# A change to a kernel

A Trainium2 kernel in raw Bass. Each change is traced through the code before it is run; then its result is given, and at the end why.

## The inputs

From the reference program:

~~~python
D_MODEL = 1024
BATCH = 1
SEQ = 512
DEPTH = 2
HEAD_DIM = 64
H_A = D_MODEL // HEAD_DIM
KV_A = 4
G_A = H_A // KV_A
WINDOW_A = 128
BLOCK_A = 128
H_B = D_MODEL // HEAD_DIM
DILATED_GROUPS = ((128, 1), (512, 4), (2048, 16))
N_GROUPS_B = len(DILATED_GROUPS)
BLOCK_B = 64
D_FF = -(-8 * D_MODEL // (3 * 256)) * 256
RMS_EPS = 1e-6
NEG = -1e30
DEPTH_2 = 1
CTX_LEN = 256
GRID_W = 64
H_M = 8
D_HM = 64
W_M = H_M * D_HM
H_R = 8
D_HR = 64
W_R = H_R * D_HR
MIX_W = W_M + W_R
W_LORA = 64
A_LORA = 64
G_LORA = 128
CONV_K = 3
CONV_CH = 2 * W_M + 3 * W_R
SECTION_WIDTHS = (W_M, W_M, W_R, W_R, W_R, W_M, W_M, 4 * H_M, W_LORA, W_LORA, A_LORA, G_LORA)
IN_COLS = sum(SECTION_WIDTHS)
SPLIT_POINTS = tuple(int(v) for v in np.cumsum(SECTION_WIDTHS)[:-1])
CHUNK = 64
N_GROUPS = 4
E_PER_GROUP = 8
N_EXPERTS = N_GROUPS * E_PER_GROUP
TOP_K_IN_GROUP = 2
D_EXPERT = 512
MOE_BLOCK = 256
ALPHA = (2.0 * DEPTH_2) ** 0.25
BETA = (8.0 * DEPTH_2) ** -0.25
DECAY_SCALE = math.exp(-0.5)
def setup_inputs(seed=0):
    out = dict(first_inputs(seed))
    for name, value in second_inputs(seed + 1).items():
        if name != "x":
            out[name + "_2"] = value
    return out
def setup_inputs(seed=0):
    import zlib
    import numpy as np
    out = dict(_drawn_inputs(seed))
    spreads = {}
    factors = {'norm_mix': 3.337,
     'sink_a': 21.344,
     'ctx_2': 3.955,
     'c_ctx_2': 3.542,
     'm_bias_i_2': 14.157,
     'm_bias_f_2': 2.698,
     'm_norm_w_2': 4.641,
     'r_kk_2': 138.409,
     'r_ka_2': 3.158,
     'r_norm_w_2': 4.119,
     'r_norm_b_2': 19.394,
     'ln2_b_2': 2.823,
     'rt_g_b_2': 19.681,
     'rt_e_b_2': 14.563}
    for name, (base, spread) in spreads.items():
        noise = np.random.default_rng([zlib.crc32(name.encode()), seed]).standard_normal(out[name].shape)
        drawn = base * np.exp(spread * noise) if base else spread * noise
        out[name] = jnp.asarray(drawn.astype(out[name].dtype))
    for name, factor in factors.items():
        out[name] = (out[name] * factor).astype(out[name].dtype)
    return out
~~~

## The kernel

This version passes the check below. Parts that the changes do not touch are left out, as marked.

~~~python
from contextlib import ExitStack
import numpy as np
import concourse.bass as bass
from concourse import mybir
F32 = mybir.dt.float32
F32R = mybir.dt.float32r
U32 = mybir.dt.uint32
ALU = mybir.AluOpType
ACT = mybir.ActivationFunctionType
AX = mybir.AxisListType
P = 128
D = 1024
DC = D // P
# ... lines 14 to 19 left out
BLOCKS = 16
UNIT = BLOCKS * P
RING = 4
EPS = 1e-6
FAR = 1e33
U_QKV_A = 12 * DC // BLOCKS
# ... lines 26 to 30 left out
class Weights:
# ... lines 32 to 39 left out
    def write_hi(self, act, j, i):
        n = self.at + i
        act.wait_ge(self.loaded[n % RING], 16 * (j + (n // RING + 1)))
        if n >= 2:
            act.wait_ge(self.used, j * RING + (n - 1))
        act.copy(self.hi[n % 2][:, :], self.ring[n % RING][:, :]).then_inc(self.hi_ready, 1)
    def write_lo(self, pool, j, i):
        n = self.at + i
        pool.wait_ge(self.hi_ready, j * RING + (self.split_at(n) + 1))
        pool.tensor_tensor(self.lo[n % RING][:, :], self.ring[n % RING][:, :],
                           self.hi[n % 2][:, :].bitcast(F32), ALU.subtract).then_inc(self.lo_ready, 1)
# ... lines 51 to 59 left out
    def load(self, sp, n):
        sp.dma_start(self.ring[n % RING][:, :], self.stream[n]).then_inc(self.loaded[n % RING], 16)
    def feed(self, sp, units, ahead=RING, first=0):
# ... lines 63 to 77 left out
def over(eng, count, step, body, least=2):
    whole = count // step if count // step >= least else 0
    if whole:
        with eng.Fori(0, whole) as j:
# ... lines 82 to 89 left out
class Core:
    def __init__(self, nc):
        self.nc, self.retired = nc, []
    def semaphores(self, name, names):
        fresh = [self.nc.alloc_semaphore(f"{name}_{n}") for n in names]
        if self.retired:
            self.nc.clear_and_free_semaphores(self.retired)
        self.retired = fresh
        return fresh
class Normed:
    NAMES = ("h_hi_ready", "h_lo_ready", "summed", "mean_ready", "root_ready", "rstd_ready", "turned", "columns_ready")
    def __init__(self, ctx, nc, c, x, h, gain, name, columns=0, fresh=False):
        self.c, self.x, self.h, self.gain, self.columns, self.fresh = c, x, h, gain, columns, fresh
        self.squares = ctx.enter_context(nc.sbuf_tensor(f"{name}_squares", [P, 2, T], F32)) if fresh else None
    def names(self):
        return self.NAMES + (Squares.NAMES if self.fresh else ())
    def use(self, semaphores):
        n = len(self.NAMES)
        (self.h_hi_ready, self.h_lo_ready, self.summed, self.mean_ready, self.root_ready, self.rstd_ready, self.turned,
         self.columns_ready) = semaphores[:n]
        if self.fresh:
            self.sq = Squares(self.c, self.x, self.squares, semaphores[n:n + 2])
        return semaphores[len(self.names()):]
# ... lines 113 to 145 stand in the diff
    def tensor(self, pe):
        if self.fresh:
            pe.wait_ge(self.sq.added, DC)
        pe.matmul(self.c.bank[5], self.c.ones[:, :], self.c.squares[:, :], start=True, stop=True).then_inc(self.summed, 1)
    def turn(self, pe):
        pe.wait_ge(self.rstd_ready, 1)
        for n in range(self.columns):
            for t in range(TT):
                tokens = self.c.rstd[:, t * P:(t + 1) * P] if n == 0 else self.c.rstd[:, :].rearrange("p (i r) -> p r i", r=4)[:, t, :]
                m = pe.transpose(self.c.bank[6 + n][:, t * P:(t + 1) * P], tokens, self.c.ident[:, :])
        m.then_inc(self.turned, 1)
class Squares:
    NAMES = ("squared", "added_up")
# ... lines 159 to 161 left out
    def square(self, act, k):
        if k >= 2:
            act.wait_ge(self.added, k - 1)
        act.activation(self.tmp[:, k % 2, :], self.x[:, k, :], ACT.Square).then_inc(self.squared, 1)
    def add(self, dve, k):
        dve.wait_ge(self.squared, k + 1)
        total = self.c.squares[:, :]
        if k == 0:
            dve.tensor_copy(total, self.tmp[:, 0, :]).then_inc(self.added, 1)
        else:
            dve.wait_ge(self.added, k)
            dve.tensor_tensor(total, total, self.tmp[:, k % 2, :], ALU.add).then_inc(self.added, 1)
def ffn_stage(nc, c, w, h, x, gain, name, next_gain=None, ahead=1):
    with ExitStack() as ctx:
        def sb(n, shape, dt=F32):
            return ctx.enter_context(nc.sbuf_tensor(f"{name}_{n}", shape, dt))
        hidden = sb("hidden_hi", [P, FC, T], F32R), sb("hidden_lo", [P, FC, T], F32R)
        silu, whole = sb("silu", [P, 2, T]), sb("whole", [P, 2, T])
        normed, squares_of = Normed(ctx, nc, c, x, h, gain, name), sb("squares", [P, 2, T])
        zsum = sb("zsum", [P, T]) if next_gain is not None else None
        squares, added_up, gated, up_ready, z_added, sums_done, *rest = c.semaphores(
            name, ("squared", "added_up", "gated", "up_ready", "z_added", "sums_done") + normed.names() + ("gate_done", "silu_ready", "whole_ready", "hidden_hi_ready",
                   "hidden_ready", "down_done", "added"))
        sq = Squares(c, x, squares_of, (squares, added_up))
        gate_done, silu_ready, whole_ready, hidden_hi_ready, hidden_ready, down_done, added = normed.use(rest)
        bank = c.bank
        units = U_GATE_UP + U_DOWN
        with nc.Block() as block:
# ... lines 190 to 193 left out
            def _(pool):
                over(pool, units - w.split + ahead, RING, lambda j, i: w.write_lo(pool, j, w.split + i))
            @block.tensor
            def _(pe):
                def gate_up(first, j, i):
# ... lines 199 to 201 left out
                    for half in range(2):
                        for k in range(DC):
                            b = (half * DC + k) * P
                            if first + i == 0 and half == 0:
                                pe.wait_ge(normed.h_lo_ready, k + 1)
# ... lines 207 to 209 left out
                normed.tensor(pe)
# ... lines 211 to 213 left out
                pe.wait_ge(normed.mean_ready, 1)
# ... lines 215 to 230 left out
                if next_gain is not None:
                    pe.wait_ge(z_added, DC)
                    pe.matmul(bank[7], c.ones[:, :], zsum[:, :], start=True, stop=True).then_inc(sums_done, 1)
                    pe.wait_ge(sq.added, DC)
                    pe.matmul(bank[6], c.ones[:, :], c.squares[:, :], start=True, stop=True).then_inc(sums_done, 1)
            @block.scalar
            def _(act):
                for k in range(DC):
                    normed.scalar(act, k)
                w.write_hi(act, 0, 1)
                normed.root(act)
                def one(j, i):
                    act.wait_ge(gated, j * RING + (i + 1))
                    act.activation(silu[:, i % 2, :], silu[:, i % 2, :], ACT.Silu).then_inc(silu_ready, 1)
                    w.write_hi(act, j, i + 2)
# ... lines 246 to 249 left out
                for m_ in range(DC):
                    until = min(units + ahead, FC + (FC * (m_ + 1) - 1) // BLOCKS + 2)
                    for n in range(at, until):
                        w.write_hi(act, 0, n)
                    at = until
                    act.wait_ge(added, m_ + 1)
                    sq.square(act, m_)
            @block.vector
            def _(dve):
                normed.vector(dve)
# ... lines 260 to 271 left out
                for m_ in range(DC):
# ... lines 273 to 277 left out
                    if next_gain is not None:
                        col = c.cols[:, next_gain + m_:next_gain + m_ + 1]
                        dve.wait_ge(added, m_ + 1)
                        if m_ == 0:
                            dve.tensor_scalar(zsum[:, :], x[:, 0, :], col, None, ALU.mult).then_inc(z_added, 1)
# ... lines 283 to 290 left out
class ContextNorm:
    NAMES = ("ctx_summed", "ctx_mean_ready", "ctx_centered", "ctx_squared", "ctx_square_summed", "ctx_var_ready", "ctx_root_ready",
# ... lines 293 to 332 left out
    def square(self, act):
        for k in range(DC):
            act.wait_ge(self.centered, k + 1)
            act.activation(self.squares[:, k, :], self.src[:, k, :], ACT.Square).then_inc(self.squared, 1)
# ... lines 337 to 349 left out
def out_stage(nc, c, w, o, parts, x, name, kept=None, context=None):
    BANKS = 7 if context else 8
    with ExitStack() as ctx:
        chunk_done, added, o_hi_ready, o_ready, x_back, squared, added_up, *more = c.semaphores(
            name, ("chunk_done", "added", "o_hi_ready", "o_ready", "x_back", "squared", "added_up") + (ContextNorm.NAMES if context else ()))
        sq = Squares(c, x, ctx.enter_context(nc.sbuf_tensor(f"{name}_squares", [P, 2, T], F32)), (squared, added_up))
        bank = c.bank
        if context:
            context.use(more)
        with nc.Block() as block:
# ... lines 360 to 372 left out
            def _(pool):
                for n in range(w.split, U_OUT + 1):
                    w.write_lo(pool, 0, n)
            @block.scalar
            def _(act):
                for k in range(DC):
                    act.copy(parts[0][:, k, :], o[:, k, :]).then_inc(o_hi_ready, 1)
                w.write_hi(act, 0, 1)
                if context:
                    context.square(act)
                w.write_hi(act, 0, 2)
                w.write_hi(act, 0, 3)
                for m_ in range(DC):
# ... lines 386 to 389 left out
                    if m_ == 4:
                        w.write_hi(act, 0, U_OUT)
                    act.wait_ge(added, m_ + 1)
                    sq.square(act, m_)
# ... lines 394 to 412 left out
            def _(dve):
# ... lines 414 to 420 left out
                for m_ in range(DC):
# ... lines 422 to 426 left out
                    if m_ >= 1:
                        sq.add(dve, m_ - 1)
# ... lines 429 to 432 left out
                sq.add(dve, DC - 1)
    w.end(U_OUT, 1)
def project_a_stage(nc, c, w, h, x, gain, q, k_, v, scale, constants):
    KVC = 2
    bank = c.bank
    with ExitStack() as ctx:
        normed = Normed(ctx, nc, c, x, h, gain, "proj_a", columns=1, fresh=True)
        fresh = c.semaphores("proj_a", normed.names() + ("chunk_done", "copied", "v_done", "v_copied", "scale_loaded",
                                                        "constants_loaded"))
        chunk_done, copied, v_done, v_copied, scale_loaded, constants_loaded = normed.use(fresh)
        with nc.Block() as block:
            @block.sync
            def _(sp):
                sp.dma_start(scale[0], scale[1]).then_inc(scale_loaded, 16)
                for to, of in constants:
                    sp.dma_start(to, of).then_inc(constants_loaded, 16)
                w.feed(sp, U_QKV_A)
# ... lines 450 to 465 stand in the diff
                    for k in range(DC):
                        if m_ == 0:
                            pe.wait_ge(normed.h_lo_ready, k + 1)
                        b = (m_ % 2 * DC + k) * P
                        m = product(pe, bank[m_ % 4][:, :], [part[:, b:b + P] for part in unit], [part[:, k, :] for part in h],
                                    k == 0, k == DC - 1)
                    m.then_inc((chunk_done, w.used)[m_ % 2], 1)
                unit = w.parts(pe, 0, U_QKV_A - 1)
                pe.wait_ge(normed.columns_ready, 1)
                for t in range(TT):
                    for k in range(DC):
                        m = product(pe, bank[4 + t][:, 0:2 * P], [part[:, k, t * P:(t + 1) * P] for part in h],
                                    [part[:, 2 * k * P:2 * (k + 1) * P] for part in unit], k == 0, k == DC - 1)
                    m.then_inc(v_done if t < TT - 1 else w.used, 1)
# ... lines 480 to 497 stand in the diff
                        dve.wait_ge(w.used, w.at + m_ // 2 + 1)
                    if m_ < DC:
                        dve.scalar_tensor_tensor(out=q[:, m_, :], in0=bank[m_ % 4][:, :], scalar=scale[0][:, m_:m_ + 1], in1=c.rstd[:, :],
                                                 op0=ALU.mult, op1=ALU.mult).then_inc(copied, 1)
                    else:
                        dve.tensor_tensor(k_[:, m_ - DC, :], bank[m_ % 4][:, :], c.rstd[:, :], ALU.mult).then_inc(copied, 1)
                for t in range(TT):
                    if t < TT - 1:
                        dve.wait_ge(v_done, t + 1)
                    else:
                        dve.wait_ge(w.used, w.at + U_QKV_A)
                    dve.tensor_scalar(v[:, t, :], bank[4 + t][:, 0:2 * P], c.rstd_columns[:, 0, t:t + 1], None, ALU.mult).then_inc(v_copied, 1)
    w.end(U_QKV_A)
ADA_TILES = 4
ADA_WIDE = P // ADA_TILES
class Modulation:
    NAMES = ("cleared", "spread_ready", "pick_ready", "rows_turned", "strips_added", "mod_ready", "mod1_ready")
    def __init__(self, ctx, nc, c, w, cond, bias, mod, mod1):
        def sb(n, shape):
            return ctx.enter_context(nc.sbuf_tensor(f"ada_{n}", shape, F32))
# ... lines 518 to 545 left out
    def prepare(self, dve):
        dve.memset(self.spread[:, :, :], 0.0).then_inc(self.cleared, 1)
        dve.tensor_reduce(self.pick[:, :], self.c.ident[:, :].rearrange("p (n q) -> p q n", q=ADA_WIDE), AX.X, ALU.add).then_inc(self.pick_ready, 1)
# ... lines 549 to 561 left out
def attention_stage(nc, c, w, items, name, sink, project=None, modulation=None):
# ... lines 563 to 568 left out
    with ExitStack() as ctx:
        def sb(n, shape):
            return ctx.enter_context(nc.sbuf_tensor(f"{name}_{n}", shape, F32))
# ... lines 572 to 574 left out
        (scores_done, biased, negtop_ready, sink_shifted, prob_ready, sunk_ready, total_ready, rden_ready, prob_scaled,
         turned, probT_ready, out_done, out_copied, pair_chunk_done, pair_chunk_copied, *more) = c.semaphores(name, (
             "scores_done", "biased", "negtop_ready", "sink_shifted", "prob_ready", "sunk_ready", "total_ready",
             "rden_ready", "prob_scaled", "turned", "probT_ready", "out_done", "out_copied", "pair_chunk_done",
# ... lines 579 to 599 left out
        with nc.Block() as block:
# ... lines 601 to 608 left out
            if project:
                @block.gpsimd
                def _(pool):
                    for n in range(w.split, project.units + 1):
                        w.write_lo(pool, 0, n)
            if modulation:
                @block.gpsimd
                def _(pool):
                    w.write_lo(pool, 0, U_ADA)
            @block.tensor
            def _(pe):
# ... lines 620 to 629 left out
                def transposes(i, half):
# ... lines 631 to 637 left out
                    m.then_inc(turned, 1)
# ... lines 639 to 679 left out
            def _(dve):
# ... lines 681 to 700 left out
                for i in range(N + LAG + 1):
                    if i < N:
                        it = items[i]
                        dve.wait_ge(scores_done, i + 1)
                        if i >= SB:
                            dve.wait_ge(turned, 2 * (i - SB) + 2)
# ... lines 707 to 728 left out
            def _(act):
# ... lines 730 to 733 left out
                for i in range(N + LAG):
# ... lines 735 to 748 left out
                    if i >= LAG:
# ... lines 750 to 752 left out
                        for half in HALVES:
                            act.wait_ge(turned, 2 * (i - LAG) + half + 1)
# ... lines 755 to 773 left out
def attention_b_items(qk, v, dist, o):
    items = []
    for m in range(DC):
        heads = [2 * m, 2 * m + 1]
        rows = [slice(half * DH, (half + 1) * DH) for half in range(2)]
        cols = [slice(h * DH, (h + 1) * DH) for h in heads]
# ... lines 780 to 790 left out
class ProjectB:
# ... lines 792 to 794 left out
    def copy(self, eng, w, pair, j, done, copied):
        n = pair * self.chunks + j
        if n % 2 == 0:
            eng.wait_ge(done, n // 2 + 1)
        else:
            eng.wait_ge(w.used, w.at + n // 2 + 1)
# ... lines 801 to 804 left out
        if j % 2 == 0:
            eng.scalar_tensor_tensor(out=dst, in0=src, scalar=self.scale[:, pair:pair + 1], in1=rstd, op0=ALU.mult, op1=ALU.mult).then_inc(copied, 1)
        else:
            eng.tensor_tensor(dst, src, rstd, ALU.mult).then_inc(copied, 1)
def values_b_stage(nc, c, w, h, x, gain, v, dist, constants):
    with ExitStack() as ctx:
        normed = Normed(ctx, nc, c, x, h, gain, "v_b", columns=2)
        whole_dist = ctx.enter_context(nc.sbuf_tensor("whole_dist", [P, TT, T + 2 * P], F32))
        copied_act, copied_dve, dist_loaded, dist_ready, constants_loaded = normed.use(c.semaphores(
            "v_b", normed.names() + ("copied_act", "copied_dve", "dist_loaded", "dist_ready", "constants_loaded")))
        def columns(n, t):
            return c.rstd_columns[:, min(n // 2, 1), t:t + 1]
        with nc.Block() as block:
# ... lines 818 to 829 left out
            def _(pe):
                normed.tensor(pe)
                for n in range(6):
                    g = n // 2
                    if n == 1:
                        normed.turn(pe)
                        pe.wait_ge(normed.columns_ready, 2)
# ... lines 837 to 839 left out
                    for k in range(DC):
                        if k % 4 == 0:
                            unit = w.parts(pe, 0, 2 * n + k // 4)
                        if n == 0:
                            pe.wait_ge(normed.h_lo_ready, k + 1)
# ... lines 845 to 852 left out
            def _(act):
# ... lines 854 to 857 left out
                for n in range(6):
# ... lines 859 to 861 left out
                    if n == 0:
                        act.wait_ge(normed.columns_ready, 2)
                    act.wait_ge(w.used, w.at + 2 * n + 2)
                    for t in range(2):
                        act.activation(v[:, n // 2, t, n % 2 * T:(n % 2 + 1) * T], c.bank[n % 2 * 4 + t][:, :], ACT.Copy,
                                       scale=columns(n, t)).then_inc(copied_act, 1)
# ... lines 868 to 881 left out
NH = 8
CTX = 256
TA = CTX + T
# ... lines 885 to 887 left out
CONV_CHUNKS = 5 * MC
# ... lines 889 to 902 left out
class Entry:
    NAMES = ("zeroed", "mean_ready", "floor_ready", "power_ready", "power_root_ready", "x_scale_ready", "centered", "squared", "square_summed",
# ... lines 905 to 907 left out
        self.z, self.sq = room[:, 0:DC, :], room[:, DC:DC + 2, :]
# ... lines 909 to 914 left out
    def load(self, sp):
        for to, of in self.loads:
            sp.dma_start(to, of).then_inc(self.loaded, 16)
# ... lines 918 to 923 left out
    def tensor(self, pe):
        for k in range(DC):
            pe.wait_ge(self.squared, k + 1)
            pe.matmul(self.c.bank[4], self.c.ones[:, :], self.sq[:, k % 2, :], start=(k == 0), stop=(k == DC - 1)).then_inc(self.square_summed, 1)
    def scalar(self, act):
        for k in range(DC):
# ... lines 930 to 932 left out
            act.activation(self.sq[:, k % 2, :], self.z[:, k, :], ACT.Square).then_inc(self.squared, 1)
# ... lines 934 to 942 left out
    def vector(self, dve):
        c = self.c
        dve.tensor_scalar(self.mean, c.bank[7], 1.0 / D, None, ALU.mult).then_inc(self.mean_ready, 1)
        dve.wait_ge(self.mean_ready, 1)
        for k in range(DC):
            dve.scalar_tensor_tensor(out=self.z[:, k, :], in0=self.x[:, k, :], scalar=self.gain(k), in1=self.mean, op0=ALU.mult,
                                     op1=ALU.subtract).then_inc(self.centered, 1)
        dve.tensor_scalar(self.floor, c.bank[6], LN_EPS / D, LN_EPS * EPS, ALU.mult, ALU.add).then_inc(self.floor_ready, 1)
        dve.tensor_scalar(self.x_scale, c.bank[6], 1.0 / D, EPS, ALU.mult, ALU.add).then_inc(self.power_ready, 1)
        for grid, seq in self.pads:
            dve.memset(grid[:, :, :], 0.0).then_inc(self.zeroed, 1)
            dve.memset(seq[:, :], 0.0).then_inc(self.zeroed, 1)
        dve.wait_ge(self.floor_ready, 1)
        dve.wait_ge(self.square_summed, DC)
        dve.scalar_tensor_tensor(out=self.z_scale, in0=c.bank[4], scalar=1.0 / D, in1=self.floor, op0=ALU.mult, op1=ALU.add).then_inc(self.var_ready, 1)
        dve.wait_ge(self.var_root_ready, 1)
        dve.reciprocal(self.z_scale, self.z_scale).then_inc(self.scale_ready, 1)
        dve.wait_ge(self.scale_ready, 1)
        dve.wait_ge(self.centered, DC)
        def low(k):
            dve.wait_ge(self.h_hi_ready, k + 1)
            dve.tensor_tensor(self.h[1][k][:, CTX:TA], self.z[:, k, :], self.h[0][k][:, CTX:TA].bitcast(F32), ALU.subtract).then_inc(self.h_lo_ready, 1)
        for k in range(DC):
            dve.tensor_tensor(self.z[:, k, :], self.z[:, k, :], self.z_scale, ALU.mult).then_inc(self.scaled, 1)
            if k >= 2:
                low(k - 2)
        low(DC - 2)
        low(DC - 1)
        dve.wait_ge(self.power_root_ready, 1)
        dve.reciprocal(self.x_scale, self.x_scale).then_inc(self.x_scale_ready, 1)
        dve.wait_ge(self.x_scale_ready, 1)
        for k in range(DC):
            dve.scalar_tensor_tensor(out=self.x[:, k, :], in0=self.x[:, k, :], scalar=self.gain(k), in1=self.x_scale, op0=ALU.mult,
                                     op1=ALU.mult).then_inc(self.x_ready, 1)
# ... lines 977 to 979 left out
def chain_of(eng, sem):
    count = [0]
    def step(ins, wait=True):
        ins.then_inc(sem, 1)
        count[0] += 1
        if wait:
            eng.wait_ge(sem, count[0])
# ... lines 987 to 989 left out
class Gates:
# ... lines 991 to 997 left out
    def use(self, semaphores):
        (self.dve_step, self.neg_ready, self.exp_ready, self.ln_ready, self.pre_ready, self.post_ready, self.turned, self.cleared) = semaphores
    def vector(self, dve):
        R = slice(0, GR)
        u, g, small = self.u, self.g, self.small
        low, m, b, reset = (x[R, :] for x in (self.low, self.m, self.b, self.reset))
        def tiles(x):
            return x.rearrange("p (j t) -> p j t", t=P)
        step = chain_of(dve, self.dve_step)
        dve.memset(g.bm[:, :], 0.0).then_inc(self.cleared, 1)
        dve.memset(g.inter[:, :], 0.0).then_inc(self.cleared, 1)
        dve.wait_ge(self.cleared, 2)
        step(dve.memset(reset, 1.0))
        step(dve.memset(self.reset[0:32, 0:TA:P], 0.0))
        step(dve.memset(self.reset[32:GR, P - 1:TA:P], 0.0))
        step(dve.tensor_scalar(low, u.lf[R, :], 0.0, None, ALU.min))
        dve.scalar_tensor_tensor(out=b, in0=low, scalar=2.0, in1=u.lf[R, :], op0=ALU.mult, op1=ALU.subtract).then_inc(self.neg_ready, 1)
        dve.wait_ge(self.ln_ready, 1)
        step(dve.tensor_tensor(low, low, b, ALU.subtract))
        for side, rev in ((slice(0, 32), False), (slice(32, GR), True)):
            if not rev:
                step(dve.tensor_tensor_scan(self.m[side, :], self.low[side, :], u.li[side, :], 0.0, ALU.add, ALU.max))
                step(dve.tensor_tensor_scan(self.b[side, :], self.reset[side, :], self.low[side, :], 0.0, ALU.mult, ALU.add))
            else:
                for lo, hi, init in ((0, CTX, 0.0), (CTX, TA, self.m[side, 0:1])):
                    def back(x):
                        return x[side, lo:hi][:, ::-1]
                    step(dve.tensor_tensor_scan(back(self.m), back(self.low), back(u.li), init, ALU.add, ALU.max))
                    step(dve.tensor_tensor_scan(back(self.b), back(self.reset), back(self.low), 0.0, ALU.mult, ALU.add))
        step(dve.tensor_tensor(low, u.li[R, :], b, ALU.subtract))
        step(dve.tensor_tensor(b, b, m, ALU.subtract))
        step(dve.memset(small[:, :, :], 0.0))
        for d in range(2):
            side = slice(SIDE[d], SIDE[d] + 8)
            end = 0 if d else P - 1
            step(dve.tensor_copy(small[side, 1, :], g.bm[side, end:TA:P]))
            for before, tile in zip(ORDER[d], ORDER[d][1:]):
                at = before * P + end
                step(dve.tensor_copy(small[side, 0, tile:tile + 1], self.m[side, at:at + 1]))
        step(dve.tensor_tensor(tiles(g.inter[R, :]), tiles(b), small[:, 0, :].unsqueeze(2).broadcast_to([GR, TAT, P]), ALU.add))
        step(dve.tensor_tensor(tiles(reset), tiles(low), small[:, 1, :].unsqueeze(2).broadcast_to([GR, TAT, P]), ALU.add))
        dve.tensor_scalar(m, m, -1.0, None, ALU.mult).then_inc(self.pre_ready, 1)
# ... lines 1040 to 1049 left out
    def tensor(self, pe, c):
        pe.wait_ge(self.post_ready, 3)
        pe.wait_ge(self.pre_ready, 1)
        for n in range(3 * TAT):
            a, t = n // TAT, n % TAT
            pe.matmul(c.bank[6 + n // 9][:, n % 9 * GR:(n % 9 + 1) * GR], self.g.rows[a][0:GR, t * P:(t + 1) * P],
                      c.ident[0:GR, 0:GR], start=True, stop=True).then_inc(self.turned, 1)
def project_in_stage(nc, c, w, h, u, pads, entry, gates, constants):
# ... lines 1058 to 1070 left out
    def complete(eng, n):
        if ends[n]:
            eng.wait_ge(w.used, w.at + chunk_of[n] // 2 + 1)
        else:
            eng.wait_ge(chunk_done, sum(not e for e in ends[:n + 1]))
# ... lines 1076 to 1079 left out
    with nc.Block() as block:
# ... lines 1081 to 1170 left out
        def _(dve):
            entry.vector(dve)
            for m in range(CONV_CHUNKS):
# ... lines 1174 to 1178 left out
                def weight(dy, dx):
                    col = COLS["conv"] + (3 * dy + dx) * CONV_CHUNKS + m
# ... lines 1181 to 1206 left out
def gates_stage(nc, c, u, g, constants):
    cols_copied, spread, spread_copied, constants_loaded = c.semaphores("gates", ("cols_copied", "spread", "spread_copied", "constants_loaded"))
    with nc.Block() as block:
# ... lines 1210 to 1226 left out
        def _(dve):
            dve.tensor_copy(g.cols[:, 0:9, :], c.bank[6][:, 0:9 * GR].rearrange("p (n r) -> p n r", r=GR)).then_inc(cols_copied, 1)
            dve.tensor_copy(g.cols[:, 9:18, :], c.bank[7][:, 0:9 * GR].rearrange("p (n r) -> p n r", r=GR)).then_inc(cols_copied, 1)
# ... lines 1230 to 1236 left out
def mlstm_stage(nc, c, u, g, hsum):
    with ExitStack() as ctx:
        def sb(n, shape):
            return ctx.enter_context(nc.sbuf_tensor(f"ml_{n}", shape, F32))
# ... lines 1241 to 1399 left out
def rwkv_prepare_stage(nc, c, u, r, f):
    N = 2 * MC
    RB = 2
    with ExitStack() as ctx:
        def sb(n, shape):
            return ctx.enter_context(nc.sbuf_tensor(f"rp_{n}", shape, F32))
# ... lines 1406 to 1414 left out
        sq = early[:, 0:2 * TA].rearrange("p (i t) -> p i t", t=TA)
# ... lines 1416 to 1427 left out
        col = lambda name, m: c.cols[:, COLS[name] + m:COLS[name] + m + 1]
# ... lines 1429 to 1677 left out
def rwkv_stage(nc, c, r, f, masks, hsum, mixed, mo, room):
    with ExitStack() as ctx:
        def sb(n, shape, dt=F32):
            return ctx.enter_context(nc.sbuf_tensor(f"rw_{n}", shape, dt))
# ... lines 1682 to 1691 left out
        sq, st = base[0][:, :, :].rearrange("p h e -> p (h e)"), sb("st", [P, TT, 4, NH])
# ... lines 1693 to 1695 left out
        fresh = c.semaphores("rw", [f"{n}{d}" for n in names for d in both] + ["norm_step", "var_ready", "root_ready", "normed", "turned", "mixed", "masks_loaded",
# ... lines 1697 to 1701 left out
        norm_step, var_ready, root_ready, normed, turned, mixed_ready, masks_loaded, x_taken = fresh[2 * len(names):]
# ... lines 1703 to 2106 left out
class HeadNorm:
    NAMES = ("hn_heads_ready", "hn_summed", "hn_centered", "hn_squared", "hn_square_summed", "hn_var_ready", "hn_root_ready", "hn_rstd_ready",
             "hn_gain_ready", "hn_spread", "hn_shift_ready", "hn_scaled", "hn_gained", "hn_mixed_ready", "x_back")
    EARLY = 5
    def __init__(self, ctx, nc, c, mixed, g, bonus):
        self.c, self.g, self.bonus = c, g, bonus
        self.y = [mixed[:, MC + m, :] for m in range(MC)]
        self.sq, self.gain = (ctx.enter_context(nc.sbuf_tensor(f"hn_{n}", [P, MC, T], F32)) for n in ("sq", "gain"))
        self.rstd = ctx.enter_context(nc.sbuf_tensor("hn_rstd", [P, T], F32))
        self.heads = ctx.enter_context(nc.sbuf_tensor("hn_heads", [P, MC, P], F32))
# ... lines 2117 to 2121 left out
    def col(self, name, m):
# ... lines 2123 to 2138 left out
    def vector(self, dve):
        c = self.c
        for m in range(MC):
            dve.wait_ge(self.summed, m + 1)
            dve.scalar_tensor_tensor(out=self.y[m], in0=c.bank[6 + m % 2], scalar=-1.0 / DH, in1=self.y[m], op0=ALU.mult, op1=ALU.add).then_inc(self.centered, 1)
        dve.tensor_copy(self.heads.rearrange("p m (a q) -> p (m a) q", a=2),
                        c.ident[:, 0:P:16].unsqueeze(2).broadcast_to([P, 2 * MC, DH])).then_inc(self.heads_ready, 1)
        dve.wait_ge(self.square_summed, MC)
        dve.tensor_scalar(self.rstd[:, :], c.bank[5], 1.0 / DH, GN_EPS, ALU.mult, ALU.add).then_inc(self.var_ready, 1)
        for m in range(MC - 2):
            self.shift(dve, m)
        dve.wait_ge(self.root_ready, 1)
        dve.reciprocal(self.rstd[:, :], self.rstd[:, :]).then_inc(self.rstd_ready, 1)
        for m in range(MC - 2, MC):
            self.shift(dve, m)
        dve.wait_ge(self.centered, MC)
        for m in range(MC):
            dve.wait_ge(self.spread, m + 1)
            dve.tensor_tensor(self.y[m], self.y[m], c.bank[6 + m % 2], ALU.mult).then_inc(self.scaled, 1)
            dve.wait_ge(self.scaled, m + 1)
            dve.wait_ge(self.gain_ready, m + 1)
            dve.tensor_tensor(self.y[m], self.y[m], self.gain[:, m, :], ALU.mult).then_inc(self.gained, 1)
            dve.wait_ge(self.gained, m + 1)
            dve.wait_ge(self.shift_ready, m + 1)
            dve.tensor_tensor(self.y[m], self.y[m], self.bonus[:, m, :], ALU.add).then_inc(self.mixed_ready, 1)
# ... lines 2164 to 2166 left out
    def scalar(self, act):
        for m in range(MC):
            act.wait_ge(self.centered, m + 1)
            act.activation(self.sq[:, m, :], self.y[m], ACT.Square).then_inc(self.squared, 1)
        act.wait_ge(self.var_ready, 1)
        act.activation(self.rstd[:, :], self.rstd[:, :], ACT.Sqrt).then_inc(self.root_ready, 1)
        for m in range(MC):
            act.activation(self.gain[:, m, :], self.g[:, m, :], ACT.Copy, scale=self.col("r_norm_w", m)).then_inc(self.gain_ready, 1)
class Norm:
    NAMES = ("summed", "centered", "squared", "square_summed", "var_ready", "root_ready", "rstd_ready", "scaled", "placed")
# ... lines 2177 to 2201 left out
    def vector(self, dve):
        dve.wait_ge(self.summed, DC)
        for k in range(DC):
            dve.scalar_tensor_tensor(out=self.mid[:, k, :], in0=self.sums, scalar=-1.0 / D, in1=self.src[:, k, :], op0=ALU.mult,
                                     op1=ALU.add).then_inc(self.centered, 1)
        dve.wait_ge(self.square_summed, DC)
        dve.tensor_scalar(self.rstd, self.squares, 1.0 / D, LN_EPS, ALU.mult, ALU.add).then_inc(self.var_ready, 1)
        dve.wait_ge(self.root_ready, 1)
        dve.reciprocal(self.rstd, self.rstd).then_inc(self.rstd_ready, 1)
        dve.wait_ge(self.rstd_ready, 1)
        dve.wait_ge(self.centered, DC)
        for k in range(DC):
            dve.tensor_tensor(self.mid[:, k, :], self.mid[:, k, :], self.rstd, ALU.mult).then_inc(self.scaled, 1)
NOBODY = 1 << 20
def route_stage(nc, c, w, o, x, kept, g, bonus, gate, first, second, h, consts, loads, route, tokens):
    NR = E_GROUPS + EXPERTS
    rt, rt_bias, iota, earlier, pairs = consts
    with ExitStack() as ctx:
        def sb(n, shape, dt=F32):
            return ctx.enter_context(nc.sbuf_tensor(f"rt_{n}", shape, dt))
# ... lines 2222 to 2231 left out
        fresh = c.semaphores("route", [f"first_{n}" for n in Norm.NAMES] + [f"second_{n}" for n in Norm.NAMES] + list(HeadNorm.NAMES) + [
# ... lines 2233 to 2236 left out
        before, total = c.bank[0][:, 0:TT * EXPERTS], c.bank[0][:, 256:256 + EXPERTS]
        logits, small, SLOTS_AT = c.bank[4][0:NR, :], c.bank[5][:, 0:TT * NR], c.bank[1][:, 0:2 * P]
        TURN = c.wide[1], c.wide[3]
        with nc.Block() as block:
# ... lines 2241 to 2253 left out
            def _(pe):
# ... lines 2255 to 2296 left out
                for t in range(TT):
# ... lines 2298 to 2301 left out
                    mm.then_inc(turned, 1)
# ... lines 2303 to 2402 left out
            def _(act):
# ... lines 2404 to 2411 left out
                for t in range(TT):
# ... lines 2413 to 2415 left out
                    act.wait_ge(turned, t + 1)
# ... lines 2417 to 2422 left out
def experts_stage(nc, c, w, route, tokens, pair_rows):
    ALL = U_EXPERT * EXPERTS
    base = w.at
    with ExitStack() as ctx:
        def sb(n, shape, dt=F32):
            return ctx.enter_context(nc.sbuf_tensor(f"ex_{n}", shape, dt))
# ... lines 2429 to 2633 left out
def tail_stage(nc, c, route, pair_rows, x, gate, scale, shift, out):
    with ExitStack() as ctx:
        def sb(n, shape):
            return ctx.enter_context(nc.sbuf_tensor(f"tail_{n}", shape, F32))
        both, squares, rstd = sb("both", [P, TT, 2, D]), sb("squares", [P, 2, T]), sb("rstd", [P, T])
        norm = Norm(c, x, x, x, scale, shift, c.bank[0], c.bank[1], squares, rstd[:, :])
        fresh = norm.use(c.semaphores("tail", [f"norm_{n}" for n in Norm.NAMES] + [f"loaded{t}" for t in range(TT)] + [
            "grown", "scaled", "summed", "turned", "added", "stored"]))
        loaded, (grown, scaled, summed, turned, added, stored) = fresh[:TT], fresh[TT:]
        with nc.Block() as block:
# ... lines 2644 to 2658 left out
            def _(dve):
# ... lines 2660 to 2665 left out
                for k in range(DC):
                    dve.wait_ge(turned, k + 1)
# ... lines 2668 to 2672 left out
            def _(pe):
                for t in range(TT):
                    pe.wait_ge(summed, t + 1)
                    for k in range(DC):
                        mm = pe.transpose(c.bank[k][:, t * P:(t + 1) * P], both[:, t, 0, k * P:(k + 1) * P], c.ident[:, :])
                        if t == TT - 1:
                            mm.then_inc(turned, 1)
# ... lines 2680 to 2684 left out
def load_stage(nc, pairs, name):
    done = nc.alloc_semaphore(name)
# ... lines 2687 to 2694 left out
def second_block(nc, c, w, a, x, mod, mod1, ctx_parts, out, upto, dump):
    with ExitStack() as block_ctx:
        def sb(n, shape, dt=F32):
            return block_ctx.enter_context(nc.sbuf_tensor(n, shape, dt))
        c.same = sb("same", [P, P])
        col = lambda name: (lambda k: c.cols[:, COLS[name] + k:COLS[name] + k + 1])
# ... lines 2701 to 2709 left out
        with ExitStack() as mixer_ctx:
            def sm(n, shape, dt=F32):
                return mixer_ctx.enter_context(nc.sbuf_tensor(n, shape, dt))
# ... lines 2713 to 2725 left out
            with ExitStack() as in_ctx:
                def si(n, shape, dt=F32):
                    return in_ctx.enter_context(nc.sbuf_tensor(n, shape, dt))
# ... lines 2729 to 2731 left out
                with ExitStack() as m_ctx:
                    def smm(n, shape, dt=F32):
                        return m_ctx.enter_context(nc.sbuf_tensor(n, shape, dt))
# ... lines 2735 to 2739 left out
                    with ExitStack() as p_ctx:
                        def sp_(n, shape, dt=F32):
                            return p_ctx.enter_context(nc.sbuf_tensor(n, shape, dt))
# ... lines 2743 to 2762 left out
                    g.cols = smm("gate_cols", [P, 3 * TAT, GR])
# ... lines 2764 to 2774 left out
            with ExitStack() as r_ctx:
                masks = Bag()
                masks.pair = r_ctx.enter_context(nc.sbuf_tensor("pair_mask", [P, 2, 4 * P], F32))
                masks.level = r_ctx.enter_context(nc.sbuf_tensor("level_mask", [P, 2, LEVELS - 1, DH], U32))
                masks.ident = r_ctx.enter_context(nc.sbuf_tensor("half_ident", [P, DH], F32))
                masks.loads = [(masks.ident[:, :], a["half_ident"]), (masks.level[:, :, :, :], a["level_mask"]), (masks.pair[:, :, :], a["pair_mask"])]
# ... lines 2781 to 2786 left out
            first = Norm(c, x, x, x, col("ln1_g"), col("ln1_b"), c.bank[0], c.bank[1], squares, rstd[:, 0, :])
# ... lines 2788 to 2794 left out
        tail_stage(nc, c, route, pair_rows, x, at(5), col("ln2_g"), col("ln2_b"), out)
COLS = {}
def columns(names):
# ... lines 2798 to 2802 left out
N_COLS = columns([("norm_mix0", DC), ("norm_mix1", DC), ("norm_ffn0", DC), ("norm_ffn1", DC), ("norm_final", DC),
                  ("conv", 9 * CONV_CHUNKS), ("r_w0", 2 * MC), ("r_a0", MC), ("r_kk", MC), ("r_ka", MC), ("r_bonus", MC),
                  ("m_norm_w", MC), ("r_norm_w", MC), ("r_norm_b", MC), ("ln1_g", DC), ("ln1_b", DC), ("ln2_g", DC), ("ln2_b", DC)])
def first_block(nc, c, w, a, x, mod, mod1, ctx_parts, upto, dump):
    with ExitStack() as first:
        h = tuple(first.enter_context(nc.sbuf_tensor(n, [P, DC, T], F32R)) for n in ("h_hi", "h_lo"))
        w.hi = [first.enter_context(nc.sbuf_tensor(f"unit_hi{i}", [P, UNIT], F32R)) for i in range(2)]
        c.rstd, c.squares = (first.enter_context(nc.sbuf_tensor(n, [P, T], F32)) for n in ("rstd", "squares"))
        c.rstd_columns = first.enter_context(nc.sbuf_tensor("rstd_columns", [P, 2, TT], F32))
        with ExitStack() as layer:
            def sl(n, shape):
                return layer.enter_context(nc.sbuf_tensor(n, shape, F32))
# ... lines 2815 to 2832 left out
        with ExitStack() as layer:
            def sl(n, shape, dt=F32):
                return layer.enter_context(nc.sbuf_tensor(n, shape, dt))
# ... lines 2836 to 2849 left out
def program(nc, a, out, upto=99, dump=None):
    with ExitStack() as ctx:
        def sb(n, shape, dt=F32):
            return ctx.enter_context(nc.sbuf_tensor(n, shape, dt))
# ... lines 2854 to 2860 left out
        c.wide = [ctx.enter_context(nc.psum_tensor(f"wide{i}", [P, 1024], F32)) for i in range(4)]
        c.bank = [c.wide[i // 2][:, i % 2 * 512:(i % 2 + 1) * 512] for i in range(8)]
        c.ident = sb("ident", [P, P])
        c.ones = sb("ones", [P, P])
        c.cols = sb("cols", [P, N_COLS])
        c.x_at = -(-nc.sbuf_base // 32) * 32
        x = sb("x", [P, DC, T])
        units = a["weights"].shape[0]
# ... lines 2869 to 2884 stand in the diff
        mod, mod1 = sb("mod", [P, 6 * DC, 2]), sb("mod1", [P, 6 * DC, 2])
        ctx_parts = [nc.dram_tensor(n, [P, DC, CTX], F32, kind="Internal").ap() for n in ("normed_ctx_hi", "normed_ctx_lo")]
        if not first_block(nc, c, w, a, x, mod, mod1, ctx_parts, upto, dump):
            return
        second_block(nc, c, w, a, x, mod, mod1, ctx_parts, out, upto, dump)
def blocks(wt):
    k, n = wt.shape
    return wt.reshape(k // P, P, n // P, P).transpose(2, 0, 1, 3)
# ... lines 2893 to 2902 left out
def first_block_units(i):
# ... lines 2904 to 2917 left out
    for m in range(DC):
        cols = slice(m * P, (m + 1) * P)
        yield by_column_chunk(np.concatenate([b[:, g, s, cols] for g in range(3) for s in range(2)], 1))
# ... lines 2921 to 2962 left out
    before = [i[:, None] < i[None, :], i[:, None] > i[None, :]]
# ... lines 2964 to 2981 left out
def arrays_of(i):
# ... lines 2983 to 2986 left out
    cols = [i["norm_mix"][0], i["norm_mix"][1], i["norm_ffn"][0], i["norm_ffn"][1], i["norm_final"], of("conv_w"), of("r_w0"),
# ... lines 2988 to 2996 left out
    return {
# ... lines 2998 to 3002 left out
        "cols": np.ascontiguousarray(np.concatenate([feature_columns(v) for v in cols], 1)),
# ... lines 3004 to 3007 left out
        "ident": np.eye(P, dtype=np.float32),
# ... lines 3009 to 3015 left out
def kernel(**inputs):
# ... lines 3017 to 3019 left out
    arrays = {"in_" + k: v for k, v in arrays_of(inputs).items()}
# ... lines 3021 to 3025 left out
~~~

## The check

Each version is built for the chip and then run in the instruction-level simulator with its race detector on. The run must end, and the outputs must be finite and agree with the reference within bounds. A version can fail by a data race, a semaphore race, a deadlock, NaN or inf, wrong values, a read of memory that it has not written, or a refusal by the build. The simulator fills memory that was never written with NaN and refuses most reads of bytes that still belong to an earlier tile. The race detector takes semaphore waits and drains, with what follows from them, as order. Queue order serves between TensorE's matmuls and transposes, except in the row-tile case below; on another engine it does not order a compute instruction's write after an earlier compute instruction's read, whatever the distance. It also counts as data races, when nothing orders them, two engines on one PSUM bank and 32-partition quadrant, reads included; two matmuls from different row tiles of one tiling mode into one bank and quadrant; and two Pool instructions in which different Q7 cores both read or both write the same 16 partitions, the cores being counted from each operand's start partition. A wait on an engine's compute instruction covers its earlier compute instructions. Most reads of SBUF or PSUM bytes last written under another tensor's name are refused, padding included.

## Change 1, to the kernel above

~~~diff
--- before.py
+++ after.py
@@ -113,33 +113,36 @@
     def gain_of(self, k):
         return self.c.cols[:, self.gain + k:self.gain + k + 1]
     def scalar(self, act, k):
+        if self.fresh:
+            act.wait_ge(self.c.x_loaded[k], 16)
         act.activation(self.h[0][:, k, :], self.x[:, k, :], ACT.Copy, scale=self.gain_of(k)).then_inc(self.h_hi_ready, 1)
-        if self.fresh:
-            self.sq.square(act, k)
     def root(self, act):
         act.wait_ge(self.mean_ready, 1)
         act.activation(self.c.rstd[:, :], self.c.rstd[:, :], ACT.Sqrt).then_inc(self.root_ready, 1)
-    def vector(self, dve):
+    def vector(self, dve, between=None):
         c = self.c
         for k in range(DC):
             dve.wait_ge(self.h_hi_ready, k + 1)
             dve.scalar_tensor_tensor(out=self.h[1][:, k, :], in0=self.x[:, k, :], scalar=self.gain_of(k), in1=self.h[0][:, k, :].bitcast(F32),
                                      op0=ALU.mult, op1=ALU.subtract).then_inc(self.h_lo_ready, 1)
-            if self.fresh:
-                self.sq.add(dve, k)
             if k == 6 and not self.fresh:
                 self.mean(dve)
         if self.fresh:
+            between(dve)
+            for k in range(DC):
+                self.sq.add(dve, k)
             self.mean(dve)
         dve.wait_ge(self.root_ready, 1)
         dve.reciprocal(c.rstd[:, :], c.rstd[:, :]).then_inc(self.rstd_ready, 1)
         dve.wait_ge(self.rstd_ready, 1)
-        if self.columns:
-            dve.wait_ge(self.turned, 1)
-            for n in range(self.columns):
-                col = c.bank[6 + n].rearrange("p (t i) -> p t i", i=P)[:, :, 0]
-                dve.tensor_copy(c.rstd_columns[:, n, :], col).then_inc(self.columns_ready, 1)
-            dve.wait_ge(self.columns_ready, self.columns)
+        if self.columns and not self.fresh:
+            self.take_columns(dve)
+    def take_columns(self, dve):
+        dve.wait_ge(self.turned, 1)
+        for n in range(self.columns):
+            col = self.c.bank[6 + n].rearrange("p (t i) -> p t i", i=P)[:, :, 0]
+            dve.tensor_copy(self.c.rstd_columns[:, n, :], col).then_inc(self.columns_ready, 1)
+        dve.wait_ge(self.columns_ready, self.columns)
     def mean(self, dve):
         dve.wait_ge(self.summed, 1)
         dve.tensor_scalar(self.c.rstd[:, :], self.c.bank[5], 1.0 / D, EPS, ALU.mult, ALU.add).then_inc(self.mean_ready, 1)
@@ -450,16 +453,17 @@
                 sp.wait_ge(constants_loaded, 16 * len(constants))
             @block.gpsimd
             def _(pool):
-                for n in range(U_QKV_A):
+                for n in range(2, U_QKV_A):
                     w.write_lo(pool, 0, n)
             @block.tensor
             def _(pe):
                 for m_ in range(DC + KVC):
                     if m_ % 2 == 0:
                         unit = w.parts(pe, 0, m_ // 2)
-                    if m_ == 2:
+                    if m_ == 3:
                         normed.tensor(pe)
-                    if m_ == 4:
+                    if m_ == 5:
+                        pe.wait_ge(c.ident_loaded, 16)
                         normed.turn(pe)
                     if m_ >= 4:
                         pe.wait_ge(copied, m_ - 3)
@@ -480,18 +484,23 @@
             @block.scalar
             def _(act):
                 w.write_hi(act, 0, 0)
+                act.wait_ge(c.cols_loaded, 16)
                 for k in range(DC):
                     normed.scalar(act, k)
-                    if k == 1:
-                        w.write_hi(act, 0, 1)
+                w.write_hi(act, 0, 1)
+                for k in range(DC):
+                    normed.sq.square(act, k)
                 normed.root(act)
                 for n in range(2, U_QKV_A):
                     w.write_hi(act, 0, n)
             @block.vector
             def _(dve):
-                normed.vector(dve)
+                w.write_lo(dve, 0, 0)
+                normed.vector(dve, lambda eng: w.write_lo(eng, 0, 1))
                 dve.wait_ge(scale_loaded, 16)
                 for m_ in range(DC + KVC):
+                    if m_ == 4:
+                        normed.take_columns(dve)
                     if m_ % 2 == 0:
                         dve.wait_ge(chunk_done, m_ // 2 + 1)
                     else:
@@ -2869,16 +2878,19 @@
         w = Weights(ring, a["weights"], [nc.alloc_semaphore(f"loaded{i}") for i in range(RING)],
                     nc.alloc_semaphore("used"), nc.alloc_semaphore("unit_hi_ready"), nc.alloc_semaphore("unit_lo_ready"), units)
         w.lo = lo
-        inputs = nc.alloc_semaphore("inputs_loaded")
+        c.x_loaded = [nc.alloc_semaphore(f"x_loaded{k}") for k in range(DC)]
+        c.cols_loaded, c.ident_loaded = nc.alloc_semaphore("cols_loaded"), nc.alloc_semaphore("ident_loaded")
         with nc.Block() as block:
             @block.sync
             def _(sp):
-                sp.dma_start(x[:, :, :], a["x"]).then_inc(inputs, 16)
-                sp.dma_start(c.cols[:, :], a["cols"]).then_inc(inputs, 16)
-                sp.dma_start(c.ident[:, :], a["ident"]).then_inc(inputs, 16)
-                for n in range(RING):
+                w.load(sp, 0)
+                sp.dma_start(c.cols[:, :], a["cols"]).then_inc(c.cols_loaded, 16)
+                for k in range(DC):
+                    sp.dma_start(x[:, k, :], a["x"][:, k, :]).then_inc(c.x_loaded[k], 16)
+                w.load(sp, 1)
+                sp.dma_start(c.ident[:, :], a["ident"]).then_inc(c.ident_loaded, 16)
+                for n in range(2, RING):
                     w.load(sp, n)
-                sp.wait_ge(inputs, 48)
             @block.vector
             def _(dve):
                 dve.memset(c.ones[:, :], 1.0)
~~~

### Trace

1. The diff, in order.
 - `Normed.scalar`: waits `x_loaded[k]` when fresh; squaring leaves it.
 - `Normed.vector`: `between` runs after the h_lo loop, then eight adds, then `mean`. The column copy becomes `take_columns` (bank 6, `rstd_columns`, `turned`, `columns_ready`).
 - `project_a` Pool: starts at unit 2.
 - PE: the sum matmul (bank 5) moves to m_=3; `turn` (bank 6) moves to m_=5, behind `ident_loaded`.
 - Scalar: waits `cols_loaded`, then eight h_hi, hi unit 1, eight squares, root.
 - Vector: writes lo 0 and lo 1; `take_columns` comes at m_=4.
 - `program`: `inputs` splits into `x_loaded[0..7]`, `cols_loaded` and `ident_loaded`; x loads in eight slices; weight loads are interleaved; the final SP wait goes.

2. The removed wait, `sp.wait_ge(inputs, 48)`, protected x, cols and ident. Who now orders their first reads? ScalarE waits `cols_loaded` 16 before its loop and `x_loaded[k]` 16 before each slice. The first VectorE reads of x and cols are in the h_lo op, after `h_hi_ready` k+1, which follows ScalarE's waits. Squares read x after all eight waits. PE waits `ident_loaded` 16 before `turn`. Each semaphore has one DMA adding 16, so no other transfer can fill the count; the Trainium skill's page on DMA says only the full 16 means landed data, and asks for one semaphore per transfer in flight. `c.ones` is written by the first block's memset as before, and the block end orders it. Later readers of ident, such as `prepare`, come in later blocks, after PE's wait.

3. Shapes of the sliced load: `x[:, k, :]` is [128, 512], and `a["x"]` matched `x[:, :, :]` before, so `a["x"][:, k, :]` is the same shape with a contiguous last dim. The eight slices cover all of x. Units 0, 1, 2, 3 each load once into ring slots 0..3, and the `loaded[n]` targets are 16 as before.

4. VectorE's `write_lo(dve, 0, 0)`: it waits `hi_ready` for unit 0, incremented by `act.copy` into hi[0], which itself waited on `loaded[0]`. It reads ring[0] and hi[0], both SBUF from partition 0, and writes lo[0]; `tensor_tensor` subtract is a VectorE operation. Unit 1 uses slot 1 likewise; its hi copy sits before the squares on ScalarE.

5. Could two engines incrementing `lo_ready` let one wait be met by different increments? VectorE gives counts 1 and 2, Pool gives 3 onward. Pool's n=2 waits for the third `hi_ready`. ScalarE writes that after `normed.root`, whose `mean_ready` wait is met by a VectorE instruction issued after both lo writes and covering them. So Pool's first increment follows both VectorE ones. PE's waits for units 0 and 1 have one possible source each.

6. Reuse of the split buffers. hi[0] is overwritten by n=2: the VectorE read for lo 0 is covered by `mean_ready`, the PE read by `used` ≥ 1. n=3 overwrites hi[1]: covered by `mean_ready` and `used` ≥ 2. lo[0] is rewritten by Pool at n=4: hi 4 waits `used` ≥ 3, so PE has finished unit 0, having itself waited for VectorE's lo[0]; `hi_ready` carries this to Pool. For ring slot 0 the refill rule in `feed` is left out; PE's use of unit 0 follows VectorE's read through `lo_ready`, so a wait on `used` would cover the new reader.

7. The squares. ScalarE writes tmp[0] and tmp[1]; k=2 waits `added` ≥ 1, so add 0 has read tmp[0]. k=7 waits `added` ≥ 6, so add 5 has read tmp[1]. VectorE add 0 waits `squared` 1; add 1 waits `squared` 2 and `added` 1; add 7 waits 8 and 7. PE waits `added` 8 before reading `c.squares`.

8. Is there a cycle? ScalarE: hi 0, h_hi 0..7, hi 1, squares, root. VectorE: lo 0, h_lo 0..7, lo 1, adds, mean. PE m_=0 needs lo 0 and the h_lo values; m_=1 gives `used` 1; m_=2 needs lo 1, available before the adds; m_=3 needs `added` 8, then gives `summed`. Then mean, root, reciprocal and `rstd_ready` follow. PE m_=4 needs lo 2, which needs hi 2 after root and `used` ≥ 1: both available. It then waits `copied` ≥ 1.

9. VectorE after `rstd_ready` copies m_=0..3, needing `chunk_done` 1, `used` 1, `chunk_done` 2, `used` 2, all given by PE's m_=0..3. At m_=4 it waits `turned`. PE finishes m_=4 with `copied` ≥ 1, reaches m_=5 and transposes before waiting `copied` ≥ 2. Both are reachable without VectorE's fifth copy. `take_columns` then frees VectorE. At m_=9 PE waits `copied` ≥ 6, already beyond the column step. No cycle.

10. PSUM. The product banks are m_%4, 0..3. Bank 5 is written at m_=3 and read by `mean`; PE rewrites it for v at t=1, after `columns_ready`, which a VectorE instruction later than `mean` increments. Bank 6 takes four transposes under one final increment (PE completes matmuls in order, per the Trainium skill's TensorE page), is read after `turned`, and v writes it at t=2 after `columns_ready` 1. VectorE reads bank 6 while PE may be on banks 0..3 only. `rstd` is read by both engines with no writer after the reciprocal in this stage.

11. Values: `rstd_columns` is read only by the v copies, past the `columns_ready` wait inside `take_columns`. The q and k copies use `c.rstd`, ready by `rstd_ready`. The non-fresh users (`ffn_stage`, columns 0; `values_b_stage`, columns 2) still mean at k=6 and still take columns where they did. `between` is None only where it is not called.

12. Space: SBUF is unchanged. Semaphores grow by nine held for the whole program against the 256 on the core, of which some are reserved; the large stages' name lists are left out, so the total cannot be formed.

13. Weighing: no fault follows from the printed lines. The riskiest new access is VectorE's lo writing beside Pool's on `lo_ready` and on hi[0], hi[1]; `act.wait_ge(self.mean_ready, 1)` in `root`, ahead of hi 2, closes it. The residual doubt is the semaphore total and the unseen body of `feed`. The forecast is that the version passes.

Verdict before the run: it passes the check (chance of passing: 88 in 100).

### Result

The version passed the check. It also gave the right result on a Trainium2 chip.

## Why change 1 passed

A near version deadlocked:

~~~text
DeadlockException: Deadlock detected!
simulate(): machine quiescent with 44 timeline(s) still parked — deadlock:
  core 0 I-100: parked on SemWait { wait: SyncWait { sync_type: semaphore, id: 104, ant_name: Some("used"), wait_mode: sem_ge_imm, wait_value: Some(3), wait_reg: None }, receive_overhead_ns: 0 }
  core 0 I-115: parked on SemWait { wait: SyncWait { sync_type: semaphore, id: 105, ant_name: Some("unit_hi_ready"), wait_mode: sem_ge_imm, wait_value: Some(5), wait_reg: None }, receive_overhead_ns: 35 }
[cut]
~~~

From that version to this one:

~~~diff
--- before.py
+++ after.py
@@ -136,10 +136,12 @@
         dve.reciprocal(c.rstd[:, :], c.rstd[:, :]).then_inc(self.rstd_ready, 1)
         dve.wait_ge(self.rstd_ready, 1)
-        if self.columns:
-            dve.wait_ge(self.turned, 1)
-            for n in range(self.columns):
-                col = c.bank[6 + n].rearrange("p (t i) -> p t i", i=P)[:, :, 0]
-                dve.tensor_copy(c.rstd_columns[:, n, :], col).then_inc(self.columns_ready, 1)
-            dve.wait_ge(self.columns_ready, self.columns)
+        if self.columns and not self.fresh:
+            self.take_columns(dve)
+    def take_columns(self, dve):
+        dve.wait_ge(self.turned, 1)
+        for n in range(self.columns):
+            col = self.c.bank[6 + n].rearrange("p (t i) -> p t i", i=P)[:, :, 0]
+            dve.tensor_copy(self.c.rstd_columns[:, n, :], col).then_inc(self.columns_ready, 1)
+        dve.wait_ge(self.columns_ready, self.columns)
     def mean(self, dve):
         dve.wait_ge(self.summed, 1)
@@ -498,4 +500,6 @@
                 dve.wait_ge(scale_loaded, 16)
                 for m_ in range(DC + KVC):
+                    if m_ == 4:
+                        normed.take_columns(dve)
                     if m_ % 2 == 0:
                         dve.wait_ge(chunk_done, m_ // 2 + 1)
~~~

The easiest place to break is the cycle between PE and VectorE around `turn`. PE now calls `normed.turn(pe)` at `m_ == 5`, but from `m_ >= 4` it first meets `pe.wait_ge(copied, m_ - 3)`, so it needs one q copy before it can reach the transposes. In the passing version `if self.columns and not self.fresh` keeps `dve.wait_ge(self.turned, 1)` out of `vector`. VectorE copies m_ 0 to 3 first and calls `take_columns` only at `m_ == 4`. PE then gets `copied` 1, finishes m_=4, and transposes before it asks for `copied` 2.

In the near version VectorE waits for `turned` inside `vector`, before any copy. PE stands at m_=4 on `copied` 1, so neither moves. The message shows the effect: the third `used` would come from m_=5, so waits for `used` 3 park, ScalarE's `write_hi` for n=4 among them. The wait for `unit_hi_ready` 5 is likely Pool's `write_lo` for n=4, which needs that hi part. The printed part of the message does not name the PE and VectorE pair.

The kernel before the change waited on `turned` inside `vector` too, but its PE called `turn` at `m_ == 4`, ahead of the first `copied` wait. The deciding rule comes from the code: a wait must not stand before the work its incrementer needs.

The trace in hindsight. The forecast was right. Step 9 decided it: it follows VectorE through m_=0..3, has PE finish m_=4 on `copied` 1, and places the transposes before `copied` 2, which is the order the near version lacked. Step 13 named the `lo_ready` split as the riskiest access, but the near run points to step 9's place. Step 6 on the refill of ring slot 0 rested on the left-out body of `feed`, step 4 on that of `split_at`, and steps 5, 6 and 8 on that of `w.parts`. The pass settles step 12's open semaphore total for the build, and the doubt about `feed` as far as the check and the chip run reach.

To carry over. When a matmul-side step such as `turn` moves later past a throttle wait like `copied`, check that the engine supplying that throttle does not wait for the moved step before its first increments.
